# A change to a kernel

A Trainium2 kernel in raw Bass. Each change is traced through the code before it is run; then its result is given, and at the end why.

## The inputs

From the reference program:

~~~python
D_MODEL = 1024
BATCH = 1
SEQ = 256
DEPTH = 1
CHUNK = 64
RNN_WIDTH = 1024
RNN_BLOCKS = 16
RNN_BLOCK_DIM = RNN_WIDTH // RNN_BLOCKS
CONV_WIDTH = 4
LRU_C = 8.0
FOX_HEADS = 16
FOX_HEAD_DIM = 64
FOX_WIDTH = FOX_HEADS * FOX_HEAD_DIM
QUERY_BLOCK = 128
N_BRANCHES = 2
IN_COLS = 2 * RNN_WIDTH + 3 * FOX_WIDTH + FOX_HEADS + N_BRANCHES * D_MODEL
N_EXPERTS = 32
TOP_K = 4
D_FF = 1024
SWIGLU_LIMIT = 7.0
SWIGLU_ALPHA = 1.702
RMS_EPS = 1e-6
kernel_name = "hybrid_rglru_fox_moe_block"
_drawn_inputs = setup_inputs
def setup_inputs(seed: int = 0) -> dict:
    key = jax.random.key(seed)
    ks = jax.random.split(key, 24)
    f32 = jnp.float32
    nrm = lambda k, shape, scale: jax.random.normal(k, shape, f32) * scale
    u = jax.random.uniform(ks[9], (RNN_WIDTH,), f32, 0.9, 0.999)
    sig_l = u ** (1.0 / LRU_C)
    lru_lambda = jnp.log(sig_l) - jnp.log1p(-sig_l)
    return {
        "x": nrm(ks[0], (BATCH, SEQ, D_MODEL), 1.0),
        "g_mix": 1.0 + nrm(ks[1], (D_MODEL,), 0.02),
        "w_in": nrm(ks[2], (D_MODEL, IN_COLS), D_MODEL ** -0.5),
        "conv_w": nrm(ks[3], (CONV_WIDTH, RNN_WIDTH), CONV_WIDTH ** -0.5),
        "conv_b": nrm(ks[4], (RNN_WIDTH,), 0.01),
        "w_rg": nrm(ks[5], (RNN_BLOCKS, RNN_BLOCK_DIM, RNN_BLOCK_DIM), RNN_BLOCK_DIM ** -0.5),
        "b_rg": nrm(ks[6], (RNN_WIDTH,), 0.01),
        "w_ig": nrm(ks[7], (RNN_BLOCKS, RNN_BLOCK_DIM, RNN_BLOCK_DIM), RNN_BLOCK_DIM ** -0.5),
        "b_ig": nrm(ks[8], (RNN_WIDTH,), 0.01),
        "lru_lambda": lru_lambda,
        "b_f": 2.0 + nrm(ks[10], (FOX_HEADS,), 0.1),
        "w_lru_out": nrm(ks[11], (RNN_WIDTH, D_MODEL), RNN_WIDTH ** -0.5),
        "w_fox_out": nrm(ks[12], (FOX_WIDTH, D_MODEL), FOX_WIDTH ** -0.5),
        "w_o": nrm(ks[13], (D_MODEL, D_MODEL), D_MODEL ** -0.5),
        "g_ffn": 1.0 + nrm(ks[14], (D_MODEL,), 0.02),
        "w_router": nrm(ks[15], (D_MODEL, N_EXPERTS), D_MODEL ** -0.5),
        "b_router": nrm(ks[16], (N_EXPERTS,), 0.01),
        "w_gate_up": nrm(ks[17], (N_EXPERTS, D_MODEL, 2 * D_FF), D_MODEL ** -0.5),
        "b_gate_up": nrm(ks[18], (N_EXPERTS, 2 * D_FF), 0.01),
        "w_down": nrm(ks[19], (N_EXPERTS, D_FF, D_MODEL), D_FF ** -0.5),
        "b_down": nrm(ks[20], (N_EXPERTS, D_MODEL), 0.01),
        "g_final": 1.0 + nrm(ks[21], (D_MODEL,), 0.02),
    }
def setup_inputs(seed=0):
    import zlib
    import numpy as np
    out = dict(_drawn_inputs(seed))
    spreads = {}
    factors = {'b_rg': 26.616, 'b_ig': 25.74, 'b_gate_up': 8.0, 'b_down': 8.0, 'g_final': 20.972}
    for name, (base, spread) in spreads.items():
        noise = np.random.default_rng([zlib.crc32(name.encode()), seed]).standard_normal(out[name].shape)
        drawn = base * np.exp(spread * noise) if base else spread * noise
        out[name] = __import__('jax').numpy.asarray(drawn.astype(out[name].dtype))
    for name, factor in factors.items():
        out[name] = (out[name] * factor).astype(out[name].dtype)
    return out
~~~

## The kernel

This version passes the check below. Parts that the changes do not touch are left out, as marked.

~~~python
import math
from contextlib import ExitStack
import numpy as np
import concourse.bass as bass
from concourse import mybir
F32 = mybir.dt.float32
F32R = mybir.dt.float32r
I32 = mybir.dt.int32
ALU = mybir.AluOpType
ACT = mybir.ActivationFunctionType
AX = mybir.AxisListType
P = 128
S, D = 256, 1024
TT = S // P
KT = D // P
HEADS, HD = 16, 64
F_REST, F_ROWS = 96, 112
N_EXP, TOP_K, FF = 32, 4, 1024
# ... lines 19 to 25 left out
CHUNK = 2048
MIX_RING = 8
SLOTS = 64
ROUNDS = S // SLOTS
PAIRS = N_EXP // 2
GU_CHUNKS, DN_CHUNKS = KT, KT // 2
EXP_CHUNKS = GU_CHUNKS + DN_CHUNKS
ALL_CHUNKS = N_EXP * EXP_CHUNKS
GU_PIECES, DN_PIECES = GU_CHUNKS // 2, DN_CHUNKS // 2
EXP_PIECES = GU_PIECES + DN_PIECES
ALL_PIECES = N_EXP * EXP_PIECES
C_LRU, C_K, C_Q, C_V, C_LG, C_GL, C_GF, C_WL, C_WF, C_WO = (4 * i for i in range(10))
MIX_CHUNKS = 40
# ... lines 39 to 44 stand in the diff
USER_BEFORE, USES, LAST_USER = [], [], {}
for _q, _s in enumerate(SLOT_OF):
# ... lines 47 to 52 stand in the diff
                 w_lru_out, w_fox_out, w_o, g_ffn, w_router, b_router, w_gate_up, b_gate_up,
                 w_down, b_down, g_final, out):
    ctx = ExitStack()
    with ctx:
        def sb(name, shape, dt=F32):
            return ctx.enter_context(nc.sbuf_tensor(name, shape, dt))
        def bank(name):
            return ctx.enter_context(nc.psum_tensor(name, [P, 512], F32))
        def sem(name):
            return ctx.enter_context(nc.semaphore(name))
        def alias(name, shape, dt, at):
            return nc.alloc_sbuf_tensor_at(name, shape, dt, offset=at)
        BUF = 4 * CHUNK
# ... lines 66 to 77 left out
        mix = [alias(f"mix{i}", [P, CHUNK], F32, at) for i, at in enumerate(mix_at)]
        whi_at, wlo_at = zip(*((take(), take()) for _ in range(2)))
        w_hi = [alias(f"w_hi{i}", [P, KT, CC], F32R, at) for i, at in enumerate(whi_at)]
# ... lines 81 to 93 left out
        I = alias("I", [P, KT, S], F32, i_at)
# ... lines 95 to 101 left out
        GL = alias("GL", [P, KT, S], F32, gl_at)
# ... lines 103 to 120 left out
        stat = sb("stat", [P, 96])
# ... lines 122 to 126 left out
        flag_i = sb("flag_i", [1, 1], I32)
        def flat(t):
            return t[:, :, :].rearrange("p a b -> p (a b)")
        wrg_bd = flat(GL)[:, 0:1024].rearrange("p (j o) -> p j o", j=KT)
        wig_bd = flat(GL)[:, 1024:2048].rearrange("p (j o) -> p j o", j=KT)
        wf = flat(V)[:, 0:KT * F_ROWS].rearrange("p (k n) -> p k n", k=KT)
        fz = flat(LG)[0:F_ROWS, 0:2048].rearrange("p (n s) -> p n s", n=8)
# ... lines 134 to 136 left out
        mult = flat(lru_pad)[:, 0:2048].rearrange("p (j s) -> p j s", j=KT)
        xs = flat(K).rearrange("p (t d) -> p t d", t=TT)
        a_sq = flat(GL)[:, 0:2048].rearrange("p (j s) -> p j s", j=KT)
        mg = XC
        tmp = GL[:, 0:2, :]
        x2 = alias("x2", [P, TT, D], F32, hh_at)
# ... lines 143 to 145 left out
        assert len(slot_at) == N_SLOTS
        slot = [alias(f"slot{i}", [P, 2 * CHUNK], F32, at) for i, at in enumerate(slot_at)]
        END_SLOT = EXP_PIECES
        yo = slot[END_SLOT][:, 2048:4096].rearrange("p (t d) -> p t d", t=TT)
        def h2T_at(k):
            return x_sb[:, k % 2, k // 2 * S:(k // 2 + 1) * S]
        raw = alias("raw", [P, 1536], F32, probs_at)
        bgu_raw, bdn_raw = raw[:, 0:1024], raw[:, 1024:1536]
        bgu = alias("bgu", [P, 1024], F32R, probs_at)
        bdn = alias("bdn", [P, 512], F32R, probs_at + 4 * 1024)
# ... lines 156 to 168 stand in the diff
        onehot = alias("onehot", [P, 2, P], F32R, wr_at)
        EW = N_EXP + TOP_K
        lg, rep, top8, msk, expw = (sb(n, [P, TT, w]) for n, w in (("lg", EW), ("rep", EW), ("top8", 8), ("msk", N_EXP), ("expw", N_EXP)))
        tri, ones = sb("tri", [P, P])[:, :], sb("ones", [P, P])[:, :]
        comb = flat(GL)[:, 1920:1920 + TT * N_EXP].rearrange("p (t e) -> p t e", t=TT)
        pos = flat(GL)[:, 1792:1792 + TT * N_EXP].rearrange("p (t e) -> p t e", t=TT)
        sq = [flat(GL)[:, 0:CC], flat(GL)[:, CC:2 * CC]]
        g4 = alias("g4", [4, 2 * P], F32, lg_at)
# ... lines 177 to 184 stand in the diff
        mix_loaded = [sem(f"mix{i}_loaded") for i in range(MIX_RING)]
        loaded = [sem(f"slot{i}_loaded") for i in range(N_SLOTS)]
        x_loaded = [sem(f"x{t}_loaded") for t in range(TT)]
        rows_loaded, gatew_loaded, small_loaded, late_loaded, gfin_loaded = (
            sem(n) for n in ("rows_loaded", "gatew_loaded", "small_loaded", "late_loaded", "gfin_loaded"))
        ident_ready, pick_ready, causal_ready, neg8_ready, iota_ready, f_zeroed, tri_ready, ones_ready, gatew_zeroed = (
            sem(n) for n in ("ident_ready", "pick_ready", "causal_ready", "neg8_ready", "iota_ready", "f_zeroed", "tri_ready", "ones_ready",
                             "gatew_zeroed"))
        gp_step, act_step, dve_step = sem("gp_step"), sem("act_step"), sem("dve_step")
        chunk_done = sem("chunk_done")
        hi_ready, lo_front_ready, lo_back_ready = sem("hi_ready"), sem("lo_front_ready"), sem("lo_back_ready")
        act_evac, dve_evac = sem("act_evac"), sem("dve_evac")
        hT32_ready, hT_hi_ready, hT_lo_ready = sem("hT32_ready"), sem("hT_hi_ready"), sem("hT_lo_ready")
        y_hi_ready, y_lo_ready, o_hi_ready, o_lo_ready, m_hi_ready, m_lo_ready = (
            sem(n) for n in ("y_hi_ready", "y_lo_ready", "o_hi_ready", "o_lo_ready", "m_hi_ready", "m_lo_ready"))
        eps_ready, sumsq_ready, rms_ready, xs_ready, vec_psum, vec_ready, hT_psum, wr_ready = (
            sem(n) for n in ("eps_ready", "sumsq_ready", "rms_ready", "xs_ready", "vec_psum", "vec_ready", "hT_psum",
                             "wr_ready"))
        pad_ready, conv_even, conv_ready, gates_psum, ri_ready, loga_ready, tanh_ready, a_ready, mult2_ready, mult_ready = (
            sem(n) for n in ("pad_ready", "conv_even", "conv_ready", "gates_psum", "ri_ready", "loga_ready", "tanh_ready", "a_ready",
                             "mult2_ready", "mult_ready"))
        lam_abs, lam_exp, gelu_ready, gl_ready, gf_ready, ylru_ready, scans_done, merged_ready = (
            sem(n) for n in ("lam_abs", "lam_exp", "gelu_ready", "gl_ready", "gf_ready", "ylru_ready", "scans_done", "merged_ready"))
        f_psum, f_exp, cum_ready, s_psum, logits_ready, exp_ready, p_ready, pt_psum, pt_ready, o_psum, o_evac = (
            sem(n) for n in ("f_psum", "f_exp", "cum_ready", "s_psum", "logits_ready", "exp_ready", "p_ready", "pt_psum",
                             "pt_ready", "o_psum", "o_evac"))
        sumsq2, sumsq2_ready, rms2, rs2_ready, bgu_part_ready, bgu_split, rest_row_ready, h2T_psum, h2T_ready, router_psum, neg_top, exp_top, mask_ready, pos_psum = (
            sem(n) for n in ("sumsq2", "sumsq2_ready", "rms2", "rs2_ready", "bgu_part_ready", "bgu_split", "rest_row_ready", "h2T_psum", "h2T_ready", "router_psum", "neg_top",
                             "exp_top", "mask_ready", "pos_psum"))
        comb_ready, maxp_ready, maxT_psum, flag_ready = (
            sem(n) for n in ("comb_ready", "maxp_ready", "maxT_psum", "flag_ready"))
        sel_ready, selw_ready, onehot_ready, gathered, hga_ready, hgb_ready, gate_ready, up_ready, sig_ready, glu_ready, act_ready = (
            sem(n) for n in ("sel_ready", "selw_ready", "onehot_ready", "gathered", "hga_ready", "hgb_ready", "gate_ready",
                             "up_ready", "sig_ready", "glu_ready", "act_ready"))
        selw_transposed, selwt_ready, act_transposed, actT_ready, y_ready, scattered = (
# ... lines 220 to 228 stand in the diff
            if g in W_IN_COL:
                w, col = w_in, W_IN_COL[g] + (c - g) * CC
            else:
                w, col = {C_WL: w_lru_out, C_WF: w_fox_out, C_WO: w_o}[g], (c - g) * CC
            return w[:, col:col + CC].rearrange("(k p) n -> p k n", p=P)
        @block.sync
        def _(sp):
            for t in range(TT):
                sp.dma_start(x_sb[:, t, :], x[0, t * P:(t + 1) * P, :]).then_inc(x_loaded[t], 16)
            for src, r0 in ((g_mix, V_GMIX), (conv_b, V_CONVB), (b_rg, V_BRG), (b_ig, V_BIG), (lru_lambda, V_LAM)):
                sp.dma_start(rows[r0:r0 + KT, :], src.rearrange("(j p) -> j p", p=P)).then_inc(rows_loaded, 16)
            sp.dma_start(g4[:, :], g_ffn.rearrange("(m n) -> m n", m=4)).then_inc(rows_loaded, 16)
            sp.dma_start(rows[8:40, :], conv_w.rearrange("w (j p) -> (w j) p", p=P)).then_inc(rows_loaded, 16)
            def piece_src(e, m):
                if m < GU_PIECES:
                    return w_gate_up[bass.ds(e, 1), 2 * m * P:2 * (m + 1) * P, :].rearrange("e (p i) n -> p (e i n)", i=2)
                j = m - GU_PIECES
# ... lines 246 to 254 stand in the diff
            free_after = {mix_at[i]: (lambda c=MIX_CHUNKS - MIX_RING + i + 1: mix_split(c)) for i in range(0, MIX_RING, 2)}
            free_after[k_at] = lambda: (sp.wait_ge(s_psum, HEADS), sp.wait_ge(ylru_ready, 1))
            free_after[q_at] = lambda: (sp.wait_ge(o_psum, HEADS), sp.wait_ge(o_hi_ready, 2), sp.wait_ge(o_lo_ready, 2))
            free_after[hl_at] = lambda: (sp.wait_ge(chunk_done, C_WF + 4), sp.wait_ge(m_lo_ready, 4))
            free_after[lp_at] = lambda: sp.wait_ge(merged_ready, 4)
            free_after[whi_at[0]] = lambda: sp.wait_ge(chunk_done, MIX_CHUNKS - 1)
# ... lines 261 to 271 stand in the diff
                    for r0 in (0, F_REST):
                        sp.dma_start(wf[:, :, r0:r0 + HEADS], w_in[:, F_COL:F_COL + HEADS].rearrange("(k p) n -> p k n", p=P)).then_inc(small_loaded, 16)
                        sp.dma_start(bf[r0:r0 + HEADS, :], b_f.rearrange("(h a) -> h a", a=1)).then_inc(small_loaded, 16)
                    sp.dma_start(wr[:, :, :].rearrange("p (m i) n -> p m (i n)", i=2),
                                 w_router.rearrange("(m p i) n -> p m (i n)", p=P, i=2)).then_inc(small_loaded, 16)
                    sp.dma_start(brt[:, :], b_router.rearrange("(a n) -> a n", a=1).broadcast_to([P, N_EXP])).then_inc(small_loaded, 16)
                if c == C_WO:
                    load_expert_piece(0)
                if c >= MIX_RING:
                    sp.wait_ge(lo_front_ready, c - MIX_RING + 1)
                    sp.wait_ge(lo_back_ready, c - MIX_RING + 1)
                sp.dma_start(mix[c % MIX_RING].rearrange("p (k n) -> p k n", k=KT),
                             mixer_chunk_src(c)).then_inc(mix_loaded[c % MIX_RING], 16)
            for q in range(1, ALL_PIECES):
                load_expert_piece(q)
            sp.wait_ge(flag_ready, 1)
            over = sp.value_load(flag_i[0:1, 0:1], min_val=0, max_val=1)
            with sp.If(over > 0):
                sp.wait_ge(chunk_done, MIX_CHUNKS + ALL_CHUNKS)
                with sp.Fori(1, ROUNDS) as r:
                    with sp.Fori(0, N_EXP) as e:
                        for m in range(EXP_PIECES):
                            sp.wait_ge(chunk_done, r * ALL_CHUNKS + e * EXP_CHUNKS + (MIX_CHUNKS + 2 * m - EXP_CHUNKS + 2))
# ... lines 295 to 303 stand in the diff
            def link(ins):
                steps[0] += 1
                ins.then_inc(gp_step, 1)
                g.wait_ge(gp_step, steps[0])
# ... lines 308 to 310 left out
            g.memset(flat(GL), 0.0).then_inc(gatew_zeroed, 1)
# ... lines 312 to 325 left out
            for h in (0, SLOTS):
                g.memset(same_half[h:h + SLOTS, h:h + SLOTS], 1.0).then_inc(pick_ready, 1)
                g.wait_ge(pick_ready, 2 + h // SLOTS)
# ... lines 329 to 354 left out
            g.tensor_tensor(bdn[:, :], bdn_raw, bdn_part[:, :].bitcast(F32), ALU.subtract).then_inc(bdn_split, 1)
            g.wait_ge(chunk_done, MIX_CHUNKS + 2 * LAST_USER[END_SLOT] + 2)
            g.dma_start(gfin_b, g_final.rearrange("(a n) -> a n", a=1).broadcast_to([P, D])).then_inc(gfin_loaded, 16)
        @block.scalar
        def _(act):
# ... lines 360 to 365 left out
            act.activation(lru_pad[:, 0:4, 0:S], x_sb[:, 0, :].rearrange("p (a b) -> p a b", a=4), ACT.Square,
                           accum_out=stat[:, 0:1]).then_inc(sumsq_ready, 1)
            act.wait_ge(sumsq_ready, TT)
            act.wait_ge(eps_ready, 1)
            act.activation(stat[:, 2:4], stat[:, 0:2], ACT.Sqrt, scale=1.0 / D, bias=epsc[:, 0:1]).then_inc(rms_ready, 1)
            def evac(c):
                g, j = c // 4 * 4, c % 4
                act.wait_ge(chunk_done, c + 1)
                src = pj[c % 2][:, :].rearrange("p (a s) -> p a s", a=2)
# ... lines 375 to 380 left out
                act.activation(dst, src, ACT.Identity).then_inc(act_evac, 1)
            def split(c):
                act.wait_ge(mix_loaded[c % MIX_RING], 16 * (c // MIX_RING + 1))
                if c >= 2:
                    act.wait_ge(chunk_done, c - 1)
                act.activation(w_hi[c % 2][:, :, :], mix[c % MIX_RING].rearrange("p (k n) -> p k n", k=KT),
                               ACT.Identity).then_inc(hi_ready, 1)
# ... lines 388 to 393 left out
            for j in range(4):
                act.wait_ge(hT32_ready, 2 * j + 2)
                act.activation(hT_hi[:, 2 * j:2 * j + 2, :], hT32[:, 2 * j:2 * j + 2, :], ACT.Identity).then_inc(hT_hi_ready, 1)
# ... lines 397 to 417 left out
            for s in range(HEADS + 2):
                if s >= 1:
                    after_chunk(C_V - 1 + s)
                if s < HEADS:
                    act.wait_ge(logits_ready, s + 1)
                    for q, (lo, hi) in enumerate(((0, P), (P, 3 * P))):
                        n = 2 * (s % 2) + q
                        act.activation(L[:, s % 2, lo:hi], L[:, s % 2, lo:hi], ACT.Exp, scale=1 / math.sqrt(HD),
                                       bias=stat[:, 8 + n:9 + n], accum_out=stat[:, 12 + n:13 + n]).then_inc(exp_ready, 1)
                if s % 2 == 0 and s >= 4:
                    j = s // 2 - 2
                    act.wait_ge(o_psum, 2 * j + 2)
                    act.activation(Q[:, j, :], ob[j % 2][:, 0:S], ACT.Identity).then_inc(o_evac, 1)
# ... lines 431 to 436 left out
                if s == 10:
                    act.wait_ge(ylru_ready, 1)
                    act.wait_ge(scans_done, 1)
                    act.activation(y_hi[:, :, :], XC[:, :, :], ACT.Identity).then_inc(y_hi_ready, 1)
                if s == 12:
                    act.wait_ge(act_evac, C_GL + 4)
                    act.activation(GL[:, :, :], GL[:, :, :], ACT.Sigmoid).then_inc(gl_ready, 1)
                if s == 16:
# ... lines 445 to 447 left out
                    act.activation(hT_hi[:, 0:6, :], Q[:, 0:6, :], ACT.Identity).then_inc(o_hi_ready, 1)
            act.wait_ge(o_psum, HEADS)
            act.activation(Q[:, KT - 1, :], ob[1][:, 0:S], ACT.Identity).then_inc(o_evac, 1)
            act.wait_ge(o_evac, KT)
            act.activation(hT_hi[:, 6:8, :], Q[:, 6:8, :], ACT.Identity).then_inc(o_hi_ready, 1)
# ... lines 453 to 455 left out
            for j in range(4):
                if j < 3:
                    after_chunk(C_WF + j)
                act.wait_ge(chunk_done, C_WF + j + 1)
                act.wait_ge(merged_ready, j + 1)
                act.activation(y_hi[:, 2 * j:2 * j + 2, :], mg[:, 2 * j:2 * j + 2, :], ACT.Identity).then_inc(m_hi_ready, 1)
            after_chunk(C_WF + 3)
            for c in range(4):
# ... lines 464 to 466 left out
                for t in range(TT):
                    if c:
                        act.wait_ge(sumsq2, TT * (c - 1) + t + 1)
                    act.activation(sq[t], x2[:, t, c * CC:(c + 1) * CC], ACT.Square,
                                   accum_out=stat[:, 48 + 4 * t + c:49 + 4 * t + c]).then_inc(sumsq2, 1)
                if c == 2:
                    act.wait_ge(late_loaded, 128)
                    act.wait_ge(rest_row_ready, 4)
                    act.activation(bgu_part[:, :], bgu_raw, ACT.Identity, scale=rest_row[:, 0:1]).then_inc(bgu_part_ready, 1)
                    act.activation(bdn_part[:, :], bdn_raw, ACT.Identity, scale=rest_row[:, 0:1]).then_inc(bgu_part_ready, 1)
                    act.activation(nothing, epsc[:, 0:1], ACT.Sqrt).then_inc(table_sets, 1)
                if c < 3:
                    act.wait_ge(h2T_psum, c + 1)
                    act.activation(x_sb[:, :, c * CC:(c + 1) * CC], acc[c // 2][c % 2][:, :].rearrange("p (a b) -> p a b", a=2),
                                   ACT.Identity).then_inc(h2T_ready, 1)
            act.wait_ge(sumsq2_ready, 1)
            act.activation(stat[:, 22:24], stat[:, 20:22], ACT.Sqrt, scale=1.0 / D, bias=epsc[:, 0:1]).then_inc(rms2, 1)
            act.wait_ge(table_sets, 1)
            act.activation(nothing, epsc[:, 0:1], ACT.Exp).then_inc(table_sets, 1)
            for t in range(TT):
                act.wait_ge(neg_top, 1)
                act.activation(expw[:, t, :], lg[:, t, TOP_K:], ACT.Exp, bias=stat[:, 30 + t:31 + t]).then_inc(exp_top, 1)
            act.wait_ge(table_sets, 2)
            act.activation(nothing, epsc[:, 0:1], ACT.Sigmoid).then_inc(table_sets, 1)
            act.wait_ge(vec_ready, 1)
            def hg_copy(p):
                act.wait_ge(gathered, p * 2 + 1)
                for k in range(KT // 2):
                    ins = act.activation(hg[:, k, :, :], ga[:, k * P:(k + 1) * P].rearrange("p (i s) -> p i s", i=2), ACT.Identity,
                                         scale=gain[:, k // 2, k % 2:k % 2 + 1])
                ins.then_inc(hga_ready, 1)
# ... lines 498 to 506 stand in the diff
            def Y_copy(n):
                act.wait_ge(chunk_done, n * EXP_CHUNKS + (MIX_CHUNKS + EXP_CHUNKS))
# ... lines 509 to 515 stand in the diff
                actT_copy(n)
                if n % 2 == 0:
# ... lines 518 to 527 stand in the diff
                        pair, n = r * PAIRS + p, r * N_EXP + p * 2
                        hg_copy(pair)
                        sigmoid_of(n)
                        act.wait_ge(scattered, n * TT)
                        selWT_copy(pair)
                        actT_copy(n)
                        Y_copy(n)
                        sigmoid_of(n + 1)
                        actT_copy(n + 1)
                        Y_copy(n + 1)
                act.wait_ge(scattered, ROUNDS * TT * N_EXP)
            act.end_ifs()
            act.activation(stat[:, 60:61], epsc[:, 0:1], ACT.Sqrt).then_inc(rms3, 1)
# ... lines 541 to 552 stand in the diff
        def _(dve):
            v = nc.vector
            steps = [0]
            def link(ins):
                steps[0] += 1
# ... lines 558 to 566 left out
            v.tensor_tensor_reduce(out=flat(XC)[:, 0:D], in0=x_sb[:, 1, :], in1=x_sb[:, 1, :], scale=1.0, scalar=0.0,
                                   op0=ALU.mult, op1=ALU.add, accum_out=stat[:, 1:2]).then_inc(sumsq_ready, 1)
            dve.wait_ge(rms_ready, 1)
            link(v.reciprocal(stat[:, 4:6], stat[:, 2:4]))
            for t in range(TT):
                v.tensor_scalar(xs[:, t, :], x_sb[:, t, :], stat[:, 4 + t:5 + t], None, ALU.mult).then_inc(xs_ready, 1)
# ... lines 573 to 577 left out
            def split_lower(c):
                dve.wait_ge(hi_ready, c + 1)
                src = mix[c % MIX_RING].rearrange("p (k n) -> p k n", k=KT)
# ... lines 581 to 654 left out
            def merge_lru(c):
                dve.wait_ge(gl_ready, 1)
                dve.wait_ge(chunk_done, C_WL + c + 1)
                v.tensor_tensor(mg[:, 2 * c:2 * c + 2, :], pj[c % 2][:, :].rearrange("p (a s) -> p a s", a=2),
                                GL[:, 2 * c:2 * c + 2, :], ALU.mult).then_inc(dve_evac, 1)
            for s in range(HEADS + 2):
# ... lines 661 to 667 left out
                if s >= 2:
# ... lines 669 to 671 left out
                    v.tensor_copy(PT[:, s % 2, :], pt[:, 0:3 * P]).then_inc(pt_ready, 1)
# ... lines 673 to 685 left out
                if s == 0:
                    dve.wait_ge(tanh_ready, 2)
                    v.scalar_tensor_tensor(mult, a_sq, 1.0, mult, ALU.add, ALU.mult).then_inc(mult2_ready, 1)
# ... lines 689 to 721 left out
            for c in range(4):
                dve.wait_ge(gf_ready, 1)
                dve.wait_ge(chunk_done, C_WF + c + 1)
# ... lines 725 to 727 left out
                v.tensor_tensor(mg[:, 2 * c:2 * c + 2, :], mg[:, 2 * c:2 * c + 2, :], tmp, ALU.add).then_inc(merged_ready, 1)
# ... lines 729 to 736 left out
            for c in range(4):
                if C_WO + c + 2 < MIX_CHUNKS:
                    split_lower(C_WO + c + 2)
                dve.wait_ge(chunk_done, C_WO + c + 1)
                v.tensor_tensor(as_read(x2[:, :, c * CC:(c + 1) * CC]), x_sb[:, :, c * CC:(c + 1) * CC].rearrange("q t (n i) -> q t n i", i=2),
                                pj[c % 2][:, :].rearrange("q (t n i) -> q t n i", t=TT, i=2), ALU.add).then_inc(dve_evac, 1)
            dve.wait_ge(h2T_psum, 4)
            v.tensor_copy(x_sb[:, :, 3 * CC:], acc[1][1][:, :].rearrange("p (a b) -> p a b", a=2)).then_inc(h2T_last, 1)
            dve.wait_ge(sumsq2, 8)
            v.tensor_reduce(stat[:, 20:22], stat[:, 48:56].rearrange("p (t c) -> p t c", t=TT), AX.X, ALU.add).then_inc(sumsq2_ready, 1)
            dve.wait_ge(rms2, 1)
            v.reciprocal(stat[:, 26:28], stat[:, 22:24]).then_inc(rs2_ready, 1)
# ... lines 749 to 758 left out
            v.tensor_scalar(stat[:, 30:32], top8[:, :, TOP_K], -1.0, None, ALU.mult).then_inc(neg_top, 1)
# ... lines 760 to 764 left out
            def combine_weights():
# ... lines 766 to 769 left out
                v.tensor_tensor(comb, expw[:, :, :], stat[:, 34:36].unsqueeze(2).broadcast_to([P, TT, N_EXP]), ALU.mult).then_inc(comb_ready, 1)
                dve.wait_ge(comb_ready, 1)
            def find_overflow():
# ... lines 773 to 775 left out
                v.tensor_copy(flag_i[0:1, 0:1], flag[0:1, 1:2]).then_inc(flag_ready, 1)
# ... lines 777 to 790 left out
            def build_sel_at(p, marks):
                v.tensor_tensor(sel, iota[:, :, :].unsqueeze(1).broadcast_to([P, TT, 2, SLOTS]),
                                pos[:, :, bass.ds(p * 2, 2)].unsqueeze(3).broadcast_to([P, TT, 2, SLOTS]),
                                ALU.is_equal).then_inc(marked, 1)
                dve.wait_ge(marked, marks + 1)
                v.tensor_tensor(sel.rearrange("p t i s -> p t (i s)"), sel.rearrange("p t i s -> p t (i s)"),
                                stat[:, 26:28].unsqueeze(2).broadcast_to([P, TT, P]), ALU.mult).then_inc(sel_ready, 1)
            def weigh_sel_at(p, marks):
                wide = [P, 2, 2, SLOTS]
                halves = [selW[:, t, :, :].rearrange("p i (u s) -> p i u s", u=2) for t in range(TT)]
                for t in range(TT):
                    v.tensor_tensor(halves[t], iota[:, :, :].unsqueeze(1).broadcast_to(wide),
                                    pos[:, t, bass.ds(p * 2, 2)].unsqueeze(2).unsqueeze(3).broadcast_to(wide),
                                    ALU.is_equal).then_inc(marked, 1)
                dve.wait_ge(marked, marks + 3)
# ... lines 806 to 810 left out
                v.tensor_tensor(onehot[:, :, :], pick[:, bass.ds(p * 2, 2)].unsqueeze(2).broadcast_to([P, 2, P]),
                                same_half[:, :].unsqueeze(1).broadcast_to([P, 2, P]), ALU.mult).then_inc(onehot_ready, 1)
            def hg_copy(p):
                dve.wait_ge(gathered, p * 2 + 2)
# ... lines 815 to 822 stand in the diff
                dve.wait_ge(sig_ready, n + 1)
                v.tensor_tensor(gate, gate, sig, ALU.mult).then_inc(glu_ready, 1)
                dve.wait_ge(up_ready, n + 1)
                dve.wait_ge(glu_ready, n + 1)
                v.scalar_tensor_tensor(up, up, 1.0, gate, ALU.add, ALU.mult).then_inc(act_ready, 1)
# ... lines 828 to 831 left out
            combine_weights()
            v.tensor_reduce(stat[:, 36:37], pos[:, :, :], AX.XY, ALU.max).then_inc(maxp_ready, 1)
            weigh_sel(0)
            dve.wait_ge(bdn_split, 1)
# ... lines 836 to 842 stand in the diff
                if n % 2 and p < PAIRS:
                    hg_copy(p)
                    if p + 1 < PAIRS:
                        build_sel(p + 1)
                    dve.wait_ge(selw_transposed, p)
                    weigh_sel(p)
                    dve.wait_ge(chunk_done, n * EXP_CHUNKS + (MIX_CHUNKS + GU_CHUNKS + 1))
                    build_onehot(p)
                if n == N_EXP - 1:
                    dve.wait_ge(flag_ready, 1)
                    over = dve.value_load(flag_i[0:1, 0:1], min_val=0, max_val=1)
            with dve.If(over > 0):
                with dve.Fori(1, ROUNDS) as r:
                    dve.wait_ge(scattered, r * (TT * N_EXP))
                    v.tensor_scalar(pos[:, :, 0:N_EXP], pos[:, :, 0:N_EXP], -float(SLOTS), None,
                                    ALU.add).then_inc(moe_round, 1)
                    with dve.Fori(0, PAIRS) as p:
                        pair, n = r * PAIRS + p, r * N_EXP + p * 2
                        dve.wait_ge(moe_round, r)
                        build_sel_at(p, pair * 3 - 3 * PAIRS)
                        dve.wait_ge(chunk_done, n * EXP_CHUNKS + MIX_CHUNKS)
                        build_onehot(p)
                        dve.wait_ge(selw_transposed, pair)
                        weigh_sel_at(p, pair * 3 - 3 * PAIRS)
                        hg_copy(pair)
                        glu_of(n)
                        glu_of(n + 1)
                dve.wait_ge(scattered, ROUNDS * TT * N_EXP)
# ... lines 871 to 879 stand in the diff
                    v.scalar_tensor_tensor(yo[:, t, h * 512:(h + 1) * 512], acc[t][h][:, :], stat[:, 44 + t:45 + t],
                                           gfin_b[:, h * 512:(h + 1) * 512], ALU.mult, ALU.mult).then_inc(final_ready, 1)
        @block.tensor
        def _(pe):
# ... lines 884 to 889 left out
            for j in range(KT):
                for t in range(TT):
# ... lines 892 to 894 left out
                    last = nc.tensor.transpose((ps[0], ps[1], pt, po)[j // 2][:, c0:c0 + P], xs[:, t, j * P:(j + 1) * P], ident[:, :])
                if j % 2:
                    last.then_inc(hT_psum, 1)
            def free_pj(c):
                if c - 2 >= C_WL:
                    pe.wait_ge(dve_evac, c - 1 - C_WL)
                elif c >= 2:
                    pe.wait_ge(act_evac, c - 1)
            def chunk(c):
# ... lines 904 to 925 left out
                last.then_inc(chunk_done, 1)
# ... lines 927 to 1024 left out
            for c in (2, 3):
                if c == 2:
                    pe.wait_ge(h2T_ready, 3)
                else:
                    pe.wait_ge(h2T_last, 1)
# ... lines 1030 to 1042 left out
            def transpose_max():
                pe.wait_ge(maxp_ready, 1)
                nc.tensor.transpose(po[0:1, 0:P], stat[:, 36:37], ident[:, :]).then_inc(maxT_psum, 1)
            def add_residual(t, h):
                for m in range(2):
                    c0 = h * 512 + m * CC
                    mm(acc[t][h][:, m * CC:(m + 1) * CC], ident[:, :], x2[:, t, c0:c0 + CC].rearrange("q (i n) -> q n i", i=2),
                       start=False, stop=True, skip_group_check=True)
            def gather_half(b):
                for k in range(b * KT // 2, (b + 1) * KT // 2):
                    for t in range(TT):
                        last = mm((ga, gb)[b][:, k % 4 * P:(k % 4 + 1) * P], x2[:, t, k * P:(k + 1) * P], sel[:, t, :, :],
                                  start=(t == 0), stop=(t == TT - 1))
                last.then_inc(gathered, 1)
            def gate_up(i, chunk_at, pair=None):
                for b in range(2):
                    mm(pj[b][:, :], onehot[:, i, :], bgu[:, b * 512:(b + 1) * 512], start=True, stop=False)
                for c in range(GU_CHUNKS):
                    w = chunk_at(c)
                    if c == KT // 2 and pair is not None:
                        pe.wait_ge(hgb_ready, pair + 1)
                    for q in range(4):
                        h = SLOTS * (q % 2)
                        last = mm(pj[q // 2][h:h + SLOTS, :], hg[:, c, i, :], w[:, q * 512:(q + 1) * 512],
                                  start=False, stop=(c == GU_CHUNKS - 1))
                    last.then_inc(chunk_done, 1)
            def transpose_selW():
                for i in range(2):
                    for t in range(TT):
                        last = nc.tensor.transpose(pj[1][:, (i * TT + t) * P:(i * TT + t + 1) * P], selW[:, t, i, :], ident[:, :])
                last.then_inc(selw_transposed, 1)
            def transpose_act():
                for j in range(4):
# ... lines 1076 to 1082 stand in the diff
                    for a in range(2):
                        f = 2 * c + a
                        for q in range(2):
                            h = SLOTS * q
                            last = mm(gb[h:h + SLOTS, :], actT[:, f % 4, f // 4, :],
                                      w[:, a * D + q * 512:a * D + (q + 1) * 512], start=False, stop=(f == KT - 1))
                    last.then_inc(chunk_done, 1)
            def scatter(i, t, first=False):
                for q in range(2):
                    h = SLOTS * q
                    last = mm(acc[t][q][:, :], selWT[h:h + SLOTS, i, t * P:(t + 1) * P], Y[h:h + SLOTS, :],
                              start=first, stop=True, skip_group_check=True)
                last.then_inc(scattered, 1)
            pe.wait_ge(sel_ready, 1)
# ... lines 1097 to 1111 stand in the diff
                else:
                    pe.wait_ge(selwt_ready, p + 1)
                gate_up(i, chunk_at, p if i == 0 else None)
                if p + 1 < PAIRS:
                    if i == 0:
                        pe.wait_ge(sel_ready, p + 2)
                    else:
                        pe.wait_ge(y_ready, n)
                    gather_half(i)
                if n == 0:
                    transpose_max()
                    pe.wait_ge(bdn_split, 1)
                if n == 1:
                    pe.wait_ge(flag_ready, 1)
# ... lines 1126 to 1128 left out
                    transpose_selW()
                if n:
                    pe.wait_ge(y_ready, n)
                    scatter(1 - i, 0, n == 1)
                pe.wait_ge(act_ready, n + 1)
# ... lines 1134 to 1145 stand in the diff
                scatter(1, t)
            with pe.If(over > 0):
                with pe.Fori(1, ROUNDS) as r:
                    with pe.Fori(0, PAIRS) as p:
                        pair = r * PAIRS + p
# ... lines 1151 to 1156 left out
                        for i in range(2):
                            n = r * N_EXP + p * 2 + i
                            def chunk_at(c):
                                if c % 2 == 0:
                                    pe.wait_ge(loaded[c // 2], n * 16 + 16 * (SLOT_OF.count(c // 2) - N_EXP + 1))
                                return slot[c // 2][:, c % 2 * CHUNK:(c % 2 + 1) * CHUNK]
                            gate_up(i, chunk_at)
                            pe.wait_ge(act_ready, n + 1)
# ... lines 1165 to 1168 left out
                            pe.wait_ge(actT_ready, n + 1)
                            pe.wait_ge(selwt_ready, pair + 1)
                            down(i, chunk_at)
                            pe.wait_ge(y_ready, n + 1)
# ... lines 1173 to 1190 left out
~~~

## The check

Each version is built for the chip and then run in the instruction-level simulator with its race detector on. The run must end, and the outputs must be finite and agree with the reference within bounds. A version can fail by a data race, a semaphore race, a deadlock, NaN or inf, wrong values, a read of memory that it has not written, or a refusal by the build. The simulator fills memory that was never written with NaN and refuses most reads of bytes that still belong to an earlier tile.

## Change 1, to the kernel above

~~~diff
--- before.py
+++ after.py
@@ -39,6 +39,9 @@
 W_IN_COL = {C_LRU: 0, C_K: 3072, C_Q: 2048, C_V: 4096, C_LG: 1024, C_GL: 5136, C_GF: 6160}
 F_COL = 5120
 assert MIX_CHUNKS % MIX_RING == 0
+PIECES = [(e, m) for e in range(N_EXP - 2) for m in range(EXP_PIECES)]
+PIECES += [(e, m) for lo, hi in ((0, GU_PIECES), (GU_PIECES, EXP_PIECES)) for e in (N_EXP - 2, N_EXP - 1) for m in range(lo, hi)]
+PLACE = {em: q for q, em in enumerate(PIECES)}
 N_SLOTS = 11
 SCRATCH = 4096
 SLOT_OF = [q % N_SLOTS for q in range(ALL_PIECES)]
@@ -47,6 +50,8 @@
     USER_BEFORE.append(LAST_USER.get(_s))
     USES.append(SLOT_OF[:_q + 1].count(_s))
     LAST_USER[_s] = _q
+EARLY_HALVES = [N_SLOTS, N_SLOTS + GU_PIECES]
+HALVED = EARLY_HALVES + [ALL_PIECES - 1]
 NVEC = 72
 V_GMIX, V_CONVW, V_CONVB, V_BRG, V_BIG, V_LAM, V_GFFN = 0, 8, 40, 48, 56, 64, 72
 def hybrid_block(nc, x, g_mix, w_in, conv_w, conv_b, w_rg, b_rg, w_ig, b_ig, lru_lambda, b_f,
@@ -156,13 +161,14 @@
         bgu_part = alias("bgu_part", [P, 1024], F32R, gl_at + 4 * 1024)
         bdn_part = alias("bdn_part", [P, 512], F32R, gl_at + 4 * 512)
         gfin_b = slot[END_SLOT][:, 0:D]
-        junk = slot[END_SLOT][:, D:D + 512]
+        junk = [slot[END_SLOT][:, D:2 * D], yo[:, 1, :]]
         gate = flat(x_sb)[:, 0:512]
         sig = flat(x_sb)[:, 512:1024]
         up = flat(x_sb)[:, 1024:1536]
         actT = flat(x_sb)[:, 1536:2048].rearrange("p (j h s) -> p j h s", h=2, s=SLOTS)
         Y = sb("Y", [P, 512])[:, :]
         hg = flat(GL)[:, 0:1024].rearrange("p (k i s) -> p k i s", k=KT, i=2)
+        actT_end = flat(GL)[:, 0:512].rearrange("p (j h s) -> p j h s", h=2, s=SLOTS)
         selWT = flat(GL)[:, 1024:1536].rearrange("p (i n) -> p i n", i=2)
         sel = flat(GL)[:, 1536:1792].rearrange("p (t i s) -> p t i s", t=TT, i=2)
         selW = alias("selW", [P, TT, 2, P], F32, bias_at)
@@ -177,8 +183,8 @@
         gain = vec[:, V_GFFN:V_GFFN + KT].rearrange("p (i m) -> p m i", i=2)
         nothing = stat[:, 68:69]
         pj = [bank("pj0"), bank("pj1")]
-        ps = [bank("s0"), bank("s1")]
-        pt, po = bank("pt"), bank("po")
+        acc_pair = [ctx.enter_context(nc.psum_tensor(n, [P, 1024], F32)) for n in ("s", "pt")]
+        ps, (pt, po) = ([both[:, 0:512], both[:, 512:1024]] for both in acc_pair)
         ga, gb = bank("ga"), bank("gb")
         ob = [po, ga]
         acc = [[ps[0], ps[1]], [pt, po]]
@@ -220,9 +226,9 @@
             sem(n) for n in ("selw_transposed", "selwt_ready", "act_transposed", "actT_ready", "y_ready",
                              "scattered"))
         moe_round = sem("moe_round")
-        end_loaded, bdn_split, table_sets, h2T_last, marked = sem("end_loaded"), sem("bdn_split"), sem("table_sets"), sem("h2T_last"), sem("marked")
-        sumsq3, sum3_ready, rms3, final_ready, out_stored = (
-            sem(n) for n in ("sumsq3", "sum3_ready", "rms3", "final_ready", "out_stored"))
+        half_loaded = [sem(f"half{i}_loaded") for i in range(len(HALVED))]
+        bdn_split, table_sets, h2T_last, marked = sem("bdn_split"), sem("table_sets"), sem("h2T_last"), sem("marked")
+        sumsq3, rms3, final_ready, out_stored = (sem(n) for n in ("sumsq3", "rms3", "final_ready", "out_stored"))
         block = ctx.enter_context(nc.Block())
         def mixer_chunk_src(c):
             g = c // 4 * 4
@@ -246,9 +252,15 @@
                 return w_down[bass.ds(e, 1), 4 * j * P:4 * (j + 1) * P, :].rearrange("e (p i) n -> p (e i n)", i=4)
             def load_piece(e, m, s):
                 sp.dma_start(slot[s][:, :], piece_src(e, m)).then_inc(loaded[s], 16)
-            def load_last_piece(e, m, s):
-                sp.dma_start(slot[s][:, 0:CHUNK], piece_src(e, m)[:, 0:CHUNK]).then_inc(loaded[s], 16)
-                sp.dma_start(slot[s][:, CHUNK:], piece_src(e, m)[:, CHUNK:]).then_inc(end_loaded, 16)
+            def load_in_halves(q, s):
+                src = piece_src(*PIECES[q])
+                if q in EARLY_HALVES:
+                    sp.wait_ge(chunk_done, MIX_CHUNKS + 2 * USER_BEFORE[q] + 1)
+                else:
+                    sp.wait_ge(chunk_done, MIX_CHUNKS + 2 * USER_BEFORE[q] + 2)
+                sp.dma_start(slot[s][:, 0:CHUNK], src[:, 0:CHUNK]).then_inc(loaded[s], 16)
+                sp.wait_ge(chunk_done, MIX_CHUNKS + 2 * USER_BEFORE[q] + 2)
+                sp.dma_start(slot[s][:, CHUNK:], src[:, CHUNK:]).then_inc(half_loaded[HALVED.index(q)], 16)
             def mix_split(c):
                 sp.wait_ge(lo_front_ready, c + 1)
                 sp.wait_ge(lo_back_ready, c + 1)
@@ -261,11 +273,13 @@
             free_after[r_at] = free_after[whi_at[1]] = lambda: sp.wait_ge(chunk_done, MIX_CHUNKS)
             def load_expert_piece(q):
                 s = SLOT_OF[q]
+                if q in HALVED:
+                    return load_in_halves(q, s)
                 if USER_BEFORE[q] is None:
                     free_after[slot_at[s]]()
                 else:
                     sp.wait_ge(chunk_done, MIX_CHUNKS + 2 * USER_BEFORE[q] + 2)
-                (load_piece if q + 1 < ALL_PIECES else load_last_piece)(q // EXP_PIECES, q % EXP_PIECES, s)
+                load_piece(*PIECES[q], s)
             for c in range(MIX_CHUNKS):
                 if c == 2:
                     sp.wait_ge(f_zeroed, 2)
@@ -295,9 +309,11 @@
                             load_piece(e, m, m)
             sp.end_ifs()
             for t in range(TT):
-                sp.wait_ge(final_ready, 2 * t + 2)
-                sp.dma_start(out[0, t * P:(t + 1) * P, :], yo[:, t, :]).then_inc(out_stored, 16)
-            sp.wait_ge(out_stored, 16 * TT)
+                for h in range(2):
+                    sp.wait_ge(final_ready, 2 * t + h + 1)
+                    sp.dma_start(out[0, t * P:(t + 1) * P, h * 512:(h + 1) * 512],
+                                 yo[:, t, h * 512:(h + 1) * 512]).then_inc(out_stored, 16)
+            sp.wait_ge(out_stored, 16 * TT * 2)
         @block.gpsimd
         def _(g):
             steps = [0]
@@ -498,9 +514,9 @@
             def sigmoid_of(n):
                 act.wait_ge(gate_ready, n + 1)
                 act.activation(sig, gate, ACT.Sigmoid, scale=ALPHA).then_inc(sig_ready, 1)
-            def actT_copy(n):
+            def actT_copy(n, to=actT):
                 act.wait_ge(act_transposed, n + 1)
-                act.activation(actT, pj[0][:, :].rearrange("p (j h s) -> p j h s", h=2, s=SLOTS), ACT.Identity).then_inc(actT_ready, 1)
+                act.activation(to, pj[0][:, :].rearrange("p (j h s) -> p j h s", h=2, s=SLOTS), ACT.Identity).then_inc(actT_ready, 1)
             def selWT_copy(p):
                 act.wait_ge(selw_transposed, p + 1)
                 act.activation(selWT, pj[1][:, :].rearrange("p (i n) -> p i n", i=2), ACT.Identity).then_inc(selwt_ready, 1)
@@ -509,7 +525,7 @@
                 act.activation(Y, gb[:, :], ACT.Identity).then_inc(y_ready, 1)
             act.wait_ge(bdn_split, 1)
             hg_copy(0)
-            for n in range(N_EXP):
+            for n in range(N_EXP - 1):
                 sigmoid_of(n)
                 if n % 2 and n + 1 < N_EXP:
                     hg_copy(n // 2 + 1)
@@ -518,10 +534,15 @@
                     if n:
                         act.wait_ge(scattered, TT * n)
                     selWT_copy(n // 2)
-                if n == N_EXP - 1:
-                    act.wait_ge(flag_ready, 1)
-                    over = act.value_load(flag_i[0:1, 0:1], min_val=0, max_val=1)
-                Y_copy(n)
+                if n < N_EXP - 2:
+                    Y_copy(n)
+            sigmoid_of(N_EXP - 1)
+            act.wait_ge(chunk_done, MIX_CHUNKS + ALL_CHUNKS - DN_CHUNKS)
+            act.activation(Y, gb[:, :], ACT.Identity).then_inc(y_ready, 1)
+            actT_copy(N_EXP - 1, actT_end)
+            act.wait_ge(flag_ready, 1)
+            over = act.value_load(flag_i[0:1, 0:1], min_val=0, max_val=1)
+            Y_copy(N_EXP - 1)
             with act.If(over > 0):
                 with act.Fori(1, ROUNDS) as r:
                     with act.Fori(0, PAIRS) as p:
@@ -541,12 +562,8 @@
             act.wait_ge(gfin_loaded, 16)
             for t in range(TT):
                 act.wait_ge(scattered, TT * N_EXP - 1 + t)
-                for h in range(2):
-                    act.activation(junk, acc[t][h][:, :], ACT.Square,
-                                   accum_out=stat[:, 40 + 2 * t + h:41 + 2 * t + h]).then_inc(sumsq3, 1)
-                    act.wait_ge(sumsq3, 2 * t + h + 1)
-            for t in range(TT):
-                act.wait_ge(sum3_ready, t + 1)
+                act.activation(junk[t], acc_pair[t][:, :], ACT.Square, accum_out=stat[:, 66 + t:67 + t]).then_inc(sumsq3, 1)
+                act.wait_ge(sumsq3, t + 1)
                 act.activation(stat[:, 64 + t:65 + t], stat[:, 66 + t:67 + t], ACT.Sqrt, scale=1.0 / D,
                                bias=epsc[:, 0:1]).then_inc(rms3, 1)
         @block.vector
@@ -815,8 +832,8 @@
                 v.tensor_tensor(hg[:, KT // 2:, :, :].rearrange("p (m i) e s -> p m i (e s)", i=2),
                                 gb[:, :].rearrange("p (m i n) -> p m i n", m=2, i=2),
                                 gain[:, KT // 4:, :].unsqueeze(3).broadcast_to([P, KT // 4, 2, P]), ALU.mult).then_inc(hgb_ready, 1)
-            def glu_of(n):
-                dve.wait_ge(chunk_done, n * EXP_CHUNKS + (MIX_CHUNKS + GU_CHUNKS))
+            def glu_of(n, chunks=None):
+                dve.wait_ge(chunk_done, n * EXP_CHUNKS + (MIX_CHUNKS + GU_CHUNKS) if chunks is None else chunks)
                 v.tensor_scalar(gate, pj[0][:, :], LIMIT, None, ALU.min).then_inc(gate_ready, 1)
                 v.tensor_scalar(up, pj[1][:, :], LIMIT, -LIMIT, ALU.min, ALU.max).then_inc(up_ready, 1)
                 dve.wait_ge(gate_ready, n + 1)
@@ -836,7 +853,7 @@
             hg_copy(0)
             build_sel(1)
             for n in range(N_EXP):
-                glu_of(n)
+                glu_of(n, MIX_CHUNKS + ALL_CHUNKS - 2 * DN_CHUNKS if n == N_EXP - 1 else None)
                 if n == 0:
                     find_overflow()
                 p = n // 2 + 1
@@ -871,9 +888,6 @@
             dve.end_ifs()
             dve.wait_ge(gfin_loaded, 16)
             for t in range(TT):
-                dve.wait_ge(sumsq3, 2 * t + 2)
-                v.tensor_tensor(stat[:, 66 + t:67 + t], stat[:, 40 + 2 * t:41 + 2 * t], stat[:, 41 + 2 * t:42 + 2 * t],
-                                ALU.add).then_inc(sum3_ready, 1)
                 dve.wait_ge(rms3, t + 2)
                 link(v.reciprocal(stat[:, 44 + t:45 + t], stat[:, 64 + t:65 + t]))
                 for h in range(2):
@@ -1076,7 +1090,7 @@
                     last = nc.tensor.transpose(pj[0][:, j * P:(j + 1) * P],
                                                up.rearrange("p (r i) -> p i r", i=4)[:, j, :], ident[:, :])
                 last.then_inc(act_transposed, 1)
-            def down(i, chunk_at):
+            def down(i, chunk_at, actT=actT):
                 mm(gb[:, :], onehot[:, i, :], bdn[:, :], start=True, stop=False)
                 for c in range(DN_CHUNKS):
                     w = chunk_at(GU_CHUNKS + c)
@@ -1097,15 +1111,17 @@
             gather_half(0)
             gather_half(1)
             pe.wait_ge(bgu_split, 1)
-            for n in range(N_EXP):
+            def chunk_of(n, c):
+                q = PLACE[n, c // 2]
+                if c % 2 == 0:
+                    pe.wait_ge(loaded[SLOT_OF[q]], 16 * USES[q])
+                elif q in HALVED:
+                    pe.wait_ge(half_loaded[HALVED.index(q)], 16)
+                return slot[SLOT_OF[q]][:, c % 2 * CHUNK:(c % 2 + 1) * CHUNK]
+            for n in range(N_EXP - 1):
                 p, i = divmod(n, 2)
                 def chunk_at(c):
-                    q = n * EXP_PIECES + c // 2
-                    if c % 2 == 0:
-                        pe.wait_ge(loaded[SLOT_OF[q]], 16 * USES[q])
-                    elif q == ALL_PIECES - 1:
-                        pe.wait_ge(end_loaded, 16)
-                    return slot[SLOT_OF[q]][:, c % 2 * CHUNK:(c % 2 + 1) * CHUNK]
+                    return chunk_of(n, c)
                 if i == 0:
                     pe.wait_ge(hga_ready, p + 1)
                     pe.wait_ge(onehot_ready, p + 1)
@@ -1134,12 +1150,25 @@
                 transpose_act()
                 if n:
                     scatter(1 - i, 1, n == 1)
+                if n == N_EXP - 2:
+                    break
                 pe.wait_ge(actT_ready, n + 1)
                 if i == 1 and p + 1 < PAIRS:
                     pe.wait_ge(hgb_ready, p + 2)
                 down(i, chunk_at)
                 if 20 <= n < 20 + 2 * TT:
                     add_residual((n - 20) // 2, n % 2)
+            pe.wait_ge(actT_ready, N_EXP - 1)
+            pe.wait_ge(selwt_ready, PAIRS)
+            gate_up(1, lambda c: chunk_of(N_EXP - 1, c))
+            down(0, lambda c: chunk_of(N_EXP - 2, c))
+            pe.wait_ge(act_ready, N_EXP)
+            transpose_act()
+            pe.wait_ge(y_ready, N_EXP - 1)
+            for t in range(TT):
+                scatter(0, t)
+            pe.wait_ge(actT_ready, N_EXP)
+            down(1, lambda c: chunk_of(N_EXP - 1, c), actT_end)
             over = pe.value_load(flag_i[0:1, 0:1], min_val=0, max_val=1)
             pe.wait_ge(y_ready, N_EXP)
             for t in range(TT):
~~~

### Trace

1. The diff, hunk by hunk.
- `PIECES`/`PLACE`: load order; the last two experts interleaved.
- `EARLY_HALVES`, `HALVED`: pieces loaded in two DMAs.
- `junk` becomes two [P,1024] regions of slot 6; `actT_end` is `flat(GL)[:, 0:512]`.
- `ps`, `pt`, `po` become views of two 1024-wide PSUM tensors.
- `half_loaded` replaces `end_loaded`; `sum3_ready` goes.
- Sync: `load_in_halves`, `load_piece(*PIECES[q], s)`, four output DMAs.
- Scalar: the loop ends at n=30, with a hand-written tail; one Square per t.
- Vector: `glu_of(n, chunks)`; the sum of halves goes.
- Tensor: `chunk_of`, a break at n=30, then gate_up 31, down 30, down 31.

2. Does load order match consumption? GU_PIECES=4, EXP_PIECES=6, ALL_PIECES=192, chunks 12 per expert. Pieces 0..179 are natural order; 180..183 are expert 30 gate/up, 184..187 expert 31 gate/up, 188..189 expert 30 down, 190..191 expert 31 down. Tensor consumes 30 gate/up (chunk_done 401..408), 31 gate/up (409..416), 30 down (417..420), 31 down (421..424). Piece q therefore ends at 40+2q+2: q=188 at 418, q=191 at 424. `USER_BEFORE` waits remain right: q=187 follows q=176, whose wait is 394, well before 409.

3. Halved pieces. q=11 is (1,5), slot 0, USER_BEFORE 0: first half waits 41, second 42. Chunk 41 is expert 0's c=0, the only reader of columns 0:2048 of that slot, so the half is free. q=15 is (2,3), slot 4, USER_BEFORE 4: waits 49 and 50; c=8 of expert 0 is count 49. q=191 is slot 4, USER_BEFORE 180, wait 402. Readers: `chunk_of(1,10)` waits `loaded[0]` at 32, `chunk_of(1,11)` waits `half_loaded[0]` at 16; likewise (2,6)/(2,7) and (31,10)/(31,11). Only the first half increments `loaded[s]`, so 16 per use still holds, and the overflow formula with `SLOT_OF.count` keeps its value. Each second half has its own semaphore, so no early engine counts mix (the Trainium skill's DMA page warns of two in-flight DMAs on one).
The source slices fit: gate/up is i=2 by 2048, so 0:2048 is row i=0; down is i=4 by 1024, so 0:2048 is rows 0 and 1.

4. Can Sync block? q=11 now starts at 41, earlier than 42. Pieces 0..10 are issued before it, and expert 0 needs only 0..5. q=190 waits 400 and q=191 waits 402; both need only pieces up to 180. No cycle.

5. PSUM space: pj0, pj1, two tensors of 4 KiB, ga, gb give 2+4+2 = 8 banks. `ps[0]` is now an access pattern; the printed uses slice or rearrange it, which patterns allow. Each half is one full bank, so each matmul still targets one bank. Uses in omitted lines cannot be checked.

6. Does `gate_up(1, ...)` for expert 31 overwrite pj too soon? pj[0] holds the act transpose of 30, read by `actT_copy(30)`; `pe.wait_ge(actT_ready, N_EXP - 1)` waits 31, which that copy delivers. pj[1] holds the selW transpose, read by `selWT_copy(15)`; `selwt_ready` at PAIRS=16 covers it. Vector's reads for 30 precede `act_ready` 31, waited before the transpose.
The scalar side at n=30: sigmoid, actT_copy, wait `scattered` 60, selWT_copy, no Y_copy. At n=30 Tensor issues both scatters of expert 29 before the break; experts 0..29 times two is 60. It is met.

7. The tail as a chain. Vector `glu_of(31, 40+384-8=416)` runs after gate_up 31; `gate_ready` 32 frees `sigmoid_of(31)`. Its write of `up` follows transpose_act(30) by Tensor order, since MATMULs complete in program order. Meanwhile down(0) reads `actT` of 30, left alone because copy 31 goes to `actT_end`. gb's former reader, `Y_copy(29)`, was covered by the `y_ready` 30 wait at n=30.
Scalar then waits 420, exactly the end of down 30, and copies gb to Y (`y_ready` 31). Y's last reader, the scatter of 29, preceded 420. Tensor waits `act_ready` 32, transposes to pj[0], waits `y_ready` 31, scatters expert 30 (`scattered` 62), waits `actT_ready` 32, runs down 31. gb is rewritten only after `y_ready` 31. Every wait has an earlier supplier; sigmoid 31 precedes the 420 wait on Scalar, and down 30 needs neither. No deadlock.

8. Is `actT_end` safe in GL 0:512, where hg's first half sits? The last reader of hg is gate_up 31; `act_transposed` 32 comes after it on Tensor, and `actT_copy` waits for it. Shape 4 by 2 by 64 is 512, matching actT. In overflow, Scalar's hg_copy waits `gathered`, incremented after down 31. `down`'s default still reads `actT` there.

9. Remaining counts: `Y_copy(31)` waits 31*12+52 = 424; its overwrite of Y follows scatter(0) in Tensor order. `y_ready` 32 lets scatter(1,0) and scatter(1,1) reach 63 and 64. onehot for pair 15 is built at n=29 and not rebuilt, so down 30 and gate_up 31 both read it intact. `flag_ready` is still waited before Scalar's value_load, and Tensor waited at n=1.

10. Final norm. Scalar waits 63 then 64 and reads `acc_pair[t]`, two banks in one instruction; the advanced page of the Trainium skill says trn2 allows that, and 1024 is below ScalarE's 4K PSUM limit. At t=0 Tensor may write pt/po while Scalar reads s: different banks. Scalar waits `sumsq3` t+1 before Sqrt, so `rms3` t+2 implies the Square has ended. Vector reads acc[t] only after it; reading acc[0] while Scalar squares acc[1] touches other banks. The removed `sumsq3` wait is thus covered through rms3.
junk[0] is slot 6 columns 1024:2048, beside gfin_b at 0:1024. junk[1] is yo[:,1,:], written by Scalar before `rms3` 3, and Vector writes there after it. Slot 6's last user is q=182, ended at 406; the gfin DMA waits exactly that.

11. Outputs: `final_ready` 1..4 in order t,h matches 2t+h+1, and each DMA reads its own half; the last wait is 64 = 4 DMAs of 16.

12. Weighing: no fault was found. The riskiest new access is the write of `actT_end` over hg, closed by `act.wait_ge(act_transposed, n + 1)` after gate_up 31; next is the half-slot load, closed by the `+ 1` wait. The forecast is a pass, with residual doubt from the omitted lines.

Verdict before the run: it passes the check (chance of passing: 90 in 100).

### Result

The version passed the check. It also gave the right result on a Trainium2 chip.

## Why change 1 passed

A near version failed with a semaphore race:

~~~text
SemaphoreRace: PE (I-5541) waits for semaphore $226 half_loaded >= 16, which can be met by SP (I-258) (incremented it to 16) and also by SP (I-268) (incremented it to 32): on hardware the wait may pass after either.
~~~

From that version to this one:

~~~diff
--- before.py
+++ after.py
@@ -227,5 +227,6 @@
                              "scattered"))
         moe_round = sem("moe_round")
-        half_loaded, bdn_split, table_sets, h2T_last, marked = sem("half_loaded"), sem("bdn_split"), sem("table_sets"), sem("h2T_last"), sem("marked")
+        half_loaded = [sem(f"half{i}_loaded") for i in range(len(HALVED))]
+        bdn_split, table_sets, h2T_last, marked = sem("bdn_split"), sem("table_sets"), sem("h2T_last"), sem("marked")
         sumsq3, rms3, final_ready, out_stored = (sem(n) for n in ("sumsq3", "rms3", "final_ready", "out_stored"))
         block = ctx.enter_context(nc.Block())
@@ -260,5 +261,5 @@
                 sp.dma_start(slot[s][:, 0:CHUNK], src[:, 0:CHUNK]).then_inc(loaded[s], 16)
                 sp.wait_ge(chunk_done, MIX_CHUNKS + 2 * USER_BEFORE[q] + 2)
-                sp.dma_start(slot[s][:, CHUNK:], src[:, CHUNK:]).then_inc(half_loaded, 16)
+                sp.dma_start(slot[s][:, CHUNK:], src[:, CHUNK:]).then_inc(half_loaded[HALVED.index(q)], 16)
             def mix_split(c):
                 sp.wait_ge(lo_front_ready, c + 1)
@@ -1116,5 +1117,5 @@
                     pe.wait_ge(loaded[SLOT_OF[q]], 16 * USES[q])
                 elif q in HALVED:
-                    pe.wait_ge(half_loaded, 16 * (HALVED.index(q) + 1))
+                    pe.wait_ge(half_loaded[HALVED.index(q)], 16)
                 return slot[SLOT_OF[q]][:, c % 2 * CHUNK:(c % 2 + 1) * CHUNK]
             for n in range(N_EXP - 1):
~~~

The likeliest break is the count behind the second halves. `HALVED` holds pieces 11, 15 and 191. Sync issues the second halves of 11 and 15 once `chunk_done` reaches 42 and 50. Tensor first waits for piece 11's second half at chunk 11 of expert 1, whose completion makes `chunk_done` 64, so nothing makes DMA 11 land before DMA 15 starts.

The near version gave all three one semaphore. Its message names the wait `half_loaded >= 16` and two increments, I-258 to 16 and I-268 to 32, likely pieces 11 and 15. Piece 191 starts after 402, when Tensor is past both earlier waits.

The rule comes from the message (a wait that different increments can meet) and from the Trainium skill's DMA page: two in-flight DMAs sharing a semaphore can fill each other's count, because up to 16 engines finish independently. Here `half_loaded[HALVED.index(q)]` gives each second half its own semaphore, so 16 means that DMA alone. The first halves stay on `loaded[s]`, once per use.

This version passed the simulator and gave the right result on a chip. No chip run of the near version is shown.

The trace in hindsight. Step 3 decided it: it gives each second half its own semaphore and names early engine counts as the danger, which is the near version's fault. Recounting gives the same numbers: 41/42, 49/50, 402, 416, 420, 424, `scattered` 60 to 64 and 8 banks. Step 12 ranks the `actT_end` write over this semaphore, though both close. Step 5 says that uses in left-out lines are unseen; step 8's overflow claim on `gathered` and step 6's on transpose_selW also rest partly on left-out lines. The passing run settles the doubt on step 5's bank views for this build. Whether the overflow branch ran is not shown.

To carry over. When a load is split into several DMAs, check whether any two that share a semaphore can be in flight together; if so, give each its own semaphore or start the later one only after the wait for the earlier one, unless the wait is for the sum of all of them, as the last wait on `out_stored` is.
